# A change to a kernel

A Trainium2 kernel in raw Bass. Each change is traced through the code before it is run; then its result is given, and at the end why.

## The inputs

From the reference program:

~~~python
D_MODEL = 1024
BATCH = 1
SEQ = 2048
DEPTH = 1
DEC_BATCH = 8
DEC_SEQ = 16
PAST_LEN = 1024
CHUNK = 64
N_META = 16
Q_BLOCK = 128
H_A = 8
DH_A = 64
H_I = 4
D_IDX = 64
TOPK_MAX = 256
H_B = 4
DH_B = 64
DV_B = 2 * DH_B
D_MIX = H_A * DH_A + H_B * DV_B
D_FF = 4 * D_MODEL
SPLITS = (H_A * DH_A, DH_A, DH_A, H_I * D_IDX, D_IDX, H_I, H_B * 2 * DH_B, H_B * 2 * DH_B, H_B * DV_B)
D_IN = H_A * DH_A + 2 * DH_A + H_I * D_IDX + D_IDX + H_I + 2 * H_B * 2 * DH_B + H_B * DV_B
EPS = 1e-6
kernel_name = "hybrid_dsa_diffattn_streaming_step"
_drawn_inputs = setup_inputs
def setup_inputs(seed: int = 0) -> dict:
    key = jax.random.key(seed)
    ks = jax.random.split(key, 24)
    f32 = jnp.float32
    nrm = lambda k, s, sc: jax.random.normal(k, s, f32) * sc
    return {
        'x_prompt': nrm(ks[0], (BATCH, SEQ, D_MODEL), 1.0),
        'x_sample': nrm(ks[1], (DEC_BATCH, DEC_SEQ, D_MODEL), 1.0),
        'cache_a_k': nrm(ks[2], (DEPTH, DEC_BATCH, PAST_LEN, DH_A), 1.0),
        'cache_a_v': nrm(ks[3], (DEPTH, DEC_BATCH, PAST_LEN, DH_A), 1.0),
        'cache_a_idx_k': nrm(ks[4], (DEPTH, DEC_BATCH, PAST_LEN, D_IDX), 1.0),
        'cache_b_k': nrm(ks[5], (DEPTH, DEC_BATCH, PAST_LEN, H_B, 2, DH_B), 1.0),
        'cache_b_v': nrm(ks[6], (DEPTH, DEC_BATCH, PAST_LEN, H_B, DV_B), 1.0),
        'meta_tokens': nrm(ks[7], (N_META, D_MODEL), 1.0),
        'attn_norm_g': 1.0 + nrm(ks[8], (DEPTH, D_MODEL), 0.02),
        'w_in': nrm(ks[9], (DEPTH, D_MODEL, D_IN), D_MODEL ** -0.5),
        'idx_k_norm_g': 1.0 + nrm(ks[10], (DEPTH, D_IDX), 0.02),
        'idx_k_norm_b': nrm(ks[11], (DEPTH, D_IDX), 0.02),
        'lambda_q1': nrm(ks[12], (DEPTH, DH_B), 0.1),
        'lambda_k1': nrm(ks[13], (DEPTH, DH_B), 0.1),
        'lambda_q2': nrm(ks[14], (DEPTH, DH_B), 0.1),
        'lambda_k2': nrm(ks[15], (DEPTH, DH_B), 0.1),
        'subln_g': 1.0 + nrm(ks[16], (DEPTH, DV_B), 0.02),
        'w_o': nrm(ks[17], (DEPTH, D_MIX, D_MODEL), D_MIX ** -0.5),
        'mlp_norm_g': 1.0 + nrm(ks[18], (DEPTH, D_MODEL), 0.02),
        'w_up': nrm(ks[19], (DEPTH, D_MODEL, D_FF), D_MODEL ** -0.5),
        'w_down': nrm(ks[20], (DEPTH, D_FF, D_MODEL), D_FF ** -0.5),
        'final_norm_g': 1.0 + nrm(ks[21], (D_MODEL,), 0.02),
    }
def setup_inputs(seed=0):
    import zlib
    import numpy as np
    out = dict(_drawn_inputs(seed))
    spreads = {}
    factors = {'lambda_q2': 8.0,
     'subln_g': 5.308,
     'mlp_norm_g': 3.489,
     'final_norm_g': 7.623,
     'idx_k_norm_b': 2.766}
    for name, (base, spread) in spreads.items():
        noise = np.random.default_rng([zlib.crc32(name.encode()), seed]).standard_normal(out[name].shape)
        drawn = base * np.exp(spread * noise) if base else spread * noise
        out[name] = __import__('jax').numpy.asarray(drawn.astype(out[name].dtype))
    for name, factor in factors.items():
        out[name] = (out[name] * factor).astype(out[name].dtype)
    return out
~~~

## The kernel

This version passes the check below. Parts that the changes do not touch are left out, as marked.

~~~python
from contextlib import ExitStack
from dataclasses import dataclass
import numpy as np
import concourse.bass as bass
from concourse import mybir
F32 = mybir.dt.float32
F32R = mybir.dt.float32r
ALU = mybir.AluOpType
ACT = mybir.ActivationFunctionType
AX = mybir.AxisListType
ds = bass.ds
P = 128
D_MODEL, D_FF = 1024, 4096
N_META, SEQ, CHUNK = 16, 2048, 64
DEC_BATCH, DEC_SEQ, PAST = 8, 16, 1024
TOPK = 256
H_A, H_I, H_B, DH, DV_B = 8, 4, 4, 64, 128
EPS = 1e-6
LAM_INIT = 0.2
PT = SEQ // P
NT = PT + 1
ROWS = N_META + NT * P
PKEYS = N_META + SEQ
SKEYS = PAST + DEC_SEQ
DC = D_MODEL // P
KM = 2 + 2 * H_B
# ... lines 27 to 31 left out
QBLK = QM // 2
# ... lines 33 to 35 left out
HALF = PT // 2
# ... lines 37 to 43 left out
def project_keys(nc, xT, x, w, gain, ident, kn_gb, z_out, t_out, rinv):
# ... lines 45 to 49 left out
    NG = len(tgroups)
# ... lines 51 to 54 left out
    with ExitStack() as ctx:
        def sb(name, shape, dt=F32):
            return ctx.enter_context(nc.sbuf_tensor(tag + name, shape, dt))
        def sem(name):
            sems.append(nc.alloc_semaphore(tag + name))
            return sems[-1]
# ... lines 61 to 186 left out
        def _(pe):
            flat = stack[:, :, :, :].rearrange("p a b c -> p (a b c)")
            def products(n, par, b):
                a, size = banks[b]
                rows = rows_of(n)
                if after(n, 1):
                    pe.wait_ge(s_z, n * NB + (b + 1 - NB))
                for c in range(DC):
                    mm = chunk(n, par, b, c)
                mm.then_inc(s_acc, 1)
# ... lines 197 to 352 left out
def project_queries(nc, xT, w, gain, scale, rinv, kT, kv, qT, qS, scores, bounds, rows):
    TG = 512
    L = 1024
# ... lines 356 to 362 left out
    halves = [-(-n // L) for n in n_of]
    tiles = [t for a, size in GROUPS[:-1] for t in range(a // P, (a + size) // P) if t > 0]
# ... lines 365 to 374 left out
    with ExitStack() as ctx:
        def sb(name, shape, dt=F32):
            return ctx.enter_context(nc.sbuf_tensor("q" + name, shape, dt))
        def sem(name):
            sems.append(nc.alloc_semaphore("q" + name))
            return sems[-1]
# ... lines 381 to 426 left out
        TURNS = (1, 4, 7)
# ... lines 428 to 446 left out
        def _(sp):
# ... lines 448 to 478 left out
            def store(s):
# ... lines 480 to 631 left out
        def _(dve):
# ... lines 633 to 643 left out
            def add_scores(u):
# ... lines 645 to 656 left out
                else:
                    dve.wait_ge(s_ia, u + 1 - halves[t])
# ... lines 659 to 730 left out
def select_step(dve, s_sel, base, k, S, D, table, junk, v, powers, widths, n, given=None, by_sign=lambda h: False,
                at=None):
# ... lines 733 to 810 left out
def picking_plan(sections, act_tiles, act_rows, dve_tiles, dve_rows, lag, early=0):
    act_plan, dve_plan, order = [], [], []
    act_i = act_h = dve_i = dve_h = 0
    bisected, closed = {("early", i): -1 for i in range(early)}, {}
    closing, mask_free = None, 0
    for s, (turns, slots) in enumerate(sections):
# ... lines 817 to 826 left out
        for _ in range(slots):
            if closing is None and mask_free <= s:
                ready = [key for key in bisected if key not in closed and (key[0] == "dve" or bisected[key] < s)]
                if ready:
                    closing = (min(ready, key=lambda key: (bisected[key], key)), 0)
                    order.append(closing[0])
            if closing is not None:
                (kind, i), part = closing
                dve.append((kind, i, "close", part))
                closing = ((kind, i), part + 1)
                if part + 1 == len(CLOSE_PARTS):
                    closed[kind, i] = s
                    closing, mask_free = None, s + lag
# ... lines 840 to 893 left out
def closing_plan(sections, turns, early, lag):
    act_plan, dve_plan, order = [], [], []
    turns = list(turns)
    bisected, closed = {("early", i): -1 for i in range(early)}, {}
    closing, mask_free = None, 0
    for s, (count, slots) in enumerate(sections):
# ... lines 900 to 905 left out
        for _ in range(slots):
            if closing is None and mask_free <= s:
                ready = [key for key in bisected if key not in closed and bisected[key] < s]
                if ready:
                    closing = (min(ready, key=lambda key: (bisected[key], key)), 0)
                    order.append(closing[0])
            if closing is not None:
                (kind, i), part = closing
                dve.append((kind, i, part))
                closing = ((kind, i), part + 1)
                if part + 1 == len(CLOSE_PARTS):
                    closed[kind, i] = s
                    closing, mask_free = None, s + lag
# ... lines 919 to 921 left out
def act_bisect(act, chain, i, h, powers, bounds):
# ... lines 923 to 926 left out
    if h == 0:
        act.wait_ge(chain.s_load[r], 16 * (i // len(chain.S) + 1))
        act.activation(widths[:, :], powers[:, :], ACT.Copy, scale=bounds[:, t:t + 1]).then_inc(chain.s_pick, 1)
    act.wait_ge(chain.s_pick, base + count_step(h, 1))
    act.activation(chain.junk[:, 0:n], chain.row(i), ACT.Sign, bias=mid if h else 0.0, scale=-1.0,
                   accum_out=cnt).then_inc(chain.s_pick, 1)
    if h == HALVINGS - 1:
        return
    act.wait_ge(chain.s_pick, base + count_step(h, 1) + 1)
    act.activation(step, cnt, ACT.Sign, bias=chain.limits[:, t:t + 1], scale=-1.0).then_inc(chain.s_pick, 1)
    act.wait_ge(chain.s_pick, base + count_step(h, 1) + 2)
    if h == 0:
        act.activation(mid, step, ACT.Copy, scale=widths[:, 1:2]).then_inc(chain.s_pick, 1)
    else:
        act.activation(mid, step, ACT.Identity, bias=mid, scale=widths[:, h + 1:h + 2]).then_inc(chain.s_pick, 1)
def dve_bisect(dve, chain, i, h, powers, bounds):
    n, t, r = chain.keys(i), chain.tiles[i], i % len(chain.S)
    if h == 0:
        dve.wait_ge(chain.s_load[r], 16 * (i // len(chain.S) + 1))
        if i > 0:
            dve.wait_ge(chain.s_pick, i * BISECT)
    first = 0 if h == 0 else count_step(h, 1)
# ... lines 949 to 963 stand in the diff
        select_step(dve, s_close, 0, 0, chain.row(i), D[:, 0:n], None, None, chain.v[r], None, chain.widths[r][:, :],
                    n, None, lambda h: by_sign, count_step(HALVINGS - 1, SEL_FIRST) + 1 + k)
def load_row(engine, chain, i, scores):
    t, n = chain.tiles[i], chain.keys(i)
    engine.dma_start(chain.row(i), scores[t * P:(t + 1) * P, 0:n]).then_inc(chain.s_load[i % len(chain.S)], 16)
def hand_over(engine, chain, i, D, s_close, s_store, closed, scores, masks):
    t, n = chain.tiles[i], chain.keys(i)
    engine.wait_ge(s_close, (closed + 1) * CLOSE)
    engine.dma_start(masks[t * P:(t + 1) * P, 0:n], D[:, 0:n]).then_inc(s_store, 16)
    if i + len(chain.S) < len(chain.tiles):
        load_row(engine, chain, i + len(chain.S), scores)
# ... lines 975 to 1002 left out
class Floor:
    def __init__(self, nc, base):
        self.nc, self.base, self.next, self.top, self.at = nc, base, 0, 0, {}
    def place(self, name, shape, dt=F32):
# ... lines 1007 to 1009 left out
        self.next += size
        self.top = max(self.top, self.next)
# ... lines 1012 to 1021 stand in the diff
    blk = [t + 2 for t in tiles]
    nearest = [P * (PT - 1 - t) for t in tiles]
    masked = [t > 0 for t in tiles]
    first_masked = 0 if masked[0] else 1
    halves = [-(-n // L) for n in n_of]
    groups = [-(-b // 4) for b in blk]
    KEYS = n_of[-1]
    XW = blk[-1] * P
    VG = groups[-1]
    NG = TN * JOBS
    SLOPE = SLOPE_A + [s for s in SLOPE_B for _ in range(2)]
    def applied(g):
        return g % JOBS < H_A or g % 2 == 1
    if True:
        def sb(name, shape, dt=F32):
            return floor.place(tag + name, shape, dt)
        def sem(name):
            return new_sem(tag + name)
        FAR = nearest[-1]
        K = sb("K", [P, KM - 1, KEYS], F32R)
        QA = [sb(f"QA{i}", [P, H_A, 2, P], F32R) for i in range(QR)]
        DA = [sb(f"DA{i}", [P, KEYS]) for i in range(2)]
        V = sb("V", [P, blk[-1], VCOLS])
        X = [sb(f"X{i}", [P, XW]) for i in range(XB)]
        QB = [sb(f"QB{i}", [P, 2 * H_B, 2, P], F32R) for i in range(QR)]
        DT = sb("DT", [P, PKEYS - FAR])
# ... lines 1048 to 1055 stand in the diff
        mx = sb("mx", [P, 4, 4])
        sm = sb("sm", [P, 4])
        ri = sb("ri", [P, 4])
# ... lines 1059 to 1061 left out
        LG = psum("LG", [P, 2, L])
        TP = [psum(f"TP{i}", [P, 4, P]) for i in range(2)]
        PV = [psum(f"PV{i}", [P, 512]) for i in range(2)]
        s_c = sem("s_c")
        s_ka = [sem(f"s_ka{t}") for t in range(TN)]
# ... lines 1067 to 1095 left out
        s_ft = sem("s_ft")
        s_fc = sem("s_fc")
        s_fs = sem("s_fs")
# ... lines 1099 to 1114 left out
        def bank_users():
            banks, bank_use = [], {}
# ... lines 1117 to 1134 left out
        bank_of, bank_use = bank_users()
        def run_sync(sp):
            def keys(t):
                a = n_of[t] - P if t else 0
                sp.dma_start(K[:, 0:1, a:n_of[t]].bitcast(F32), kT[:, 0:1, a:n_of[t]]).then_inc(s_ka[t], 16)
            def map_keys(t):
                a = n_of[t] - P if t else 0
                sp.dma_start(K[:, 1:KM - 1, a:n_of[t]].bitcast(F32), kT[:, 2:KM, a:n_of[t]]).then_inc(s_kb[t], 16)
            def queries(dst, t, first, maps, done):
                load_queries(sp, dst[t % QR][:, :, :, :].bitcast(F32), qT, first, maps // 2, T0 + t, done[t % QR])
            def values(c):
                a, b = 4 * c, min(4 * c + 4, blk[-1])
# ... lines 1147 to 1154 stand in the diff
                    sp.dma_start(QA[0][copy * DH:(copy + 1) * DH, :, :, :].bitcast(F32)
                                 .rearrange("d (h b) u q -> d h b (u q)", h=2)[:, :, part, :],
                                 qT[T0, :, part, :, :].rearrange("(h d) b u q -> d h b (u q)", h=2)).then_inc(done, 16)
                if part == first:
                    keys(0)
                    sp.dma_start(DT[:, nearest[0] - FAR:PKEYS - FAR], dist[:, nearest[0]:PKEYS]).then_inc(s_d0, 16)
            for dst, src in ((idn[:, :], ident), (DT[:, 0:nearest[0] - FAR], dist[:, FAR:nearest[0]]), (lam4, lambdas),
                             (gB[:, :], sub_g)):
                sp.dma_start(dst, src).then_inc(s_c, 16)
            for c in range(groups[0]):
# ... lines 1165 to 1185 left out
            sp.wait_ge(s_fs, 16 * TN)
# ... lines 1187 to 1222 left out
        def run_tensor(pe):
# ... lines 1224 to 1230 left out
            def logits_until(count):
                for g in range(used["logits"], min(count, NG)):
                    logits(g)
                used["logits"] = max(used["logits"], min(count, NG))
            def logits(g):
# ... lines 1236 to 1238 left out
                if m == 0:
                    pe.wait_ge(s_ka[t], 16)
# ... lines 1241 to 1260 left out
            def apply_pair(g):
# ... lines 1262 to 1270 left out
                def products(k):
                    if m == 0:
                        pe.wait_ge(s_v[k], 16)
                    if k == 0 and g >= 4:
                        pe.wait_ge(s_out, outputs_before(g - 2))
                    pe.wait_ge(s_pt, place(g + 1, k) + 1)
                    last = min(4 * k + 4, blk[t]) - 1
                    for j in range(4 * k, last + 1):
                        for r in range(2):
                            mm = pe.matmul(pv[r * DH:(r + 1) * DH, 0:P], V[:, j, 0:DH],
                                           PTr[place(g + r, k) % RING][:, j - 4 * k, :],
                                           start=(j == 0), stop=(j == blk[t] - 1), tile_position=(0, r * DH))
                            if j == last:
                                mm.then_inc(s_pvg, 1)
                for h in (g, g + 1):
                    transposes(h, 0)
                logits_until(g + 4)
                if groups[t] == 1 and m > 0:
                    fold(g - 2)
                for k in range(1, groups[t]):
                    for h in (g, g + 1):
# ... lines 1292 to 1300 stand in the diff
                a = DH + (m - H_A) // 2 * DV_B
                pv = PV[g // 2 % 2]
                def transposes(k):
                    bank = free_bank()
                    for j in range(4 * k, min(4 * k + 4, blk[t])):
                        tr = pe.transpose(bank[:, j - 4 * k, :], X[g % XB][:, j * P:(j + 1) * P], idn[:, :])
                    tr.then_inc(s_tr, 1)
                def products(k):
                    n = place(g, k)
                    if k == 0:
                        pe.wait_ge(s_out, outputs_before(g - 3))
                    pe.wait_ge(s_pt, n + 1)
                    for j in range(4 * k, min(4 * k + 4, blk[t])):
                        mm = pe.matmul(pv[:, 0:DV_B], PTr[n % RING][:, j - 4 * k, :], V[:, j, a:a + DV_B],
                                       start=(j == 0), stop=(j == blk[t] - 1))
                    mm.then_inc(s_pvg, 1)
                transposes(0)
                if m == H_A + 1:
                    fold(g - 3)
# ... lines 1320 to 1325 stand in the diff
                pe.wait_ge(s_fo, t + 1)
                for k in range(2):
                    bank = free_bank()
                    for j in range(4):
                        c = 4 * k + j
                        tr = pe.transpose(bank[:, j, :], O[t % 2][:, c * P:(c + 1) * P], idn[:, :])
                    tr.then_inc(s_ft, 1)
            pe.wait_ge(s_x0, 1)
            for i in range(WARM):
                pe.matmul(PV[0][:, :], X[0][:, 0:P], X[0][:, 0:512], start=True, stop=True)
            logits_until(FIRST - 1)
            pe.wait_ge(s_c, 64)
            for g in range(NG):
                t = g // JOBS
                if g % JOBS == 2 and t > 0:
                    finish(t - 1)
                if g % JOBS >= H_A:
# ... lines 1343 to 1349 stand in the diff
            finish(TN - 1)
        def run_scalar(act):
            def softmax(g):
                t = g // JOBS
                act.wait_ge(s_lx, halves_before(g + 1))
                if g >= 4:
                    act.wait_ge(s_ri, (g - 4) // 2 + 1)
                    if (g - 4) % JOBS >= H_A:
                        act.wait_ge(s_cf, combined_before(g - 3 + g % 2))
                k = halves[t] - 1
                act.activation(X[g % XB][:, 0:n_of[t]], X[g % XB][:, 0:n_of[t]], ACT.Exp,
                               bias=mx[:, g % 4, k:k + 1], scale=-1.0,
                               accum_out=sm[:, g % 4:g % 4 + 1]).then_inc(s_ex, 1)
            def copy(g, k):
# ... lines 1364 to 1367 left out
                if n >= RING:
                    act.wait_ge(s_pvg, n - RING + 1)
                act.activation(PTr[n % RING][:, 0:size, :], TP[bank_use[("p", n)] % 2][:, 0:size, :],
# ... lines 1371 to 1396 stand in the diff
            act.wait_ge(s_lam, 2)
            act.activation(lv[:, 2:4], lv[:, 0:2], ACT.Exp).then_inc(s_lam, 1)
            for g in range(NG):
# ... lines 1400 to 1409 left out
        def run_vector(dve):
            for i in range(XB):
                dve.memset(X[i][:, :], 0.0).then_inc(s_x0, 1)
            dve.wait_ge(s_x0, XB)
            def take(g):
# ... lines 1415 to 1417 left out
                if g >= XB:
                    if applied(g - XB):
                        dve.wait_ge(s_tr, turned(g - XB))
                    else:
                        dve.wait_ge(s_cb, combined_before(g - XB + 1))
# ... lines 1423 to 1425 left out
                for k in range(halves[t]):
                    h = halves_before(g) + k
                    a, b = k * L, min(n, k * L + L)
                    D = DA[t % 2][:, a:b] if picked else DT[:, nearest[t] - FAR + a:nearest[t] - FAR + b]
# ... lines 1430 to 1436 left out
            def invert_sums(g):
                i = g % 4
                dve.wait_ge(s_ex, g + 2)
                if g >= 4:
                    dve.wait_ge(s_out, outputs_before(g - 2))
                dve.reciprocal(ri[:, i:i + 2], sm[:, i:i + 2]).then_inc(s_ri, 1)
            def combine(g):
                n = n_of[g // JOBS]
                i, j = g % 4, combined_before(g)
                c = cf[:, j % 2:j % 2 + 1]
                dve.wait_ge(s_ri, g // 2 + 1)
                dve.tensor_scalar(c, sm[:, i:i + 1], lv[:, 5:6], ri[:, i + 1:i + 2], ALU.mult, ALU.mult)\
                    .then_inc(s_cf, 1)
                dve.wait_ge(s_cf, j + 1)
                x = X[(g + 1) % XB][:, 0:n]
                dve.scalar_tensor_tensor(x, x, c, X[g % XB][:, 0:n], ALU.mult, ALU.add).then_inc(s_cb, 1)
# ... lines 1453 to 1460 left out
            def output(g):
# ... lines 1462 to 1464 left out
                    i, a, size, b = g % 4, m * DH, DH, P + m % 2 * DH
                    dve.wait_ge(s_fold, folds_before(g - g % 2) + 1)
                else:
# ... lines 1468 to 1474 stand in the diff
                dve.wait_ge(s_out, outputs_before((t + 1) * JOBS))
                if t > 0:
# ... lines 1477 to 1479 left out
                for h in range(H_B):
                    o = O[t % 2][:, H_A * DH + h * DV_B:H_A * DH + (h + 1) * DV_B]
# ... lines 1482 to 1501 left out
            for i in range(2):
                dve.tensor_tensor_reduce(out=OM[:, i * DH:(i + 1) * DH], in0=lam4[:, 2 * i, :],
                                         in1=lam4[:, 2 * i + 1, :], scale=1.0, scalar=0.0,
# ... lines 1505 to 1511 left out
            for g in range(NG):
                t, m = divmod(g, JOBS)
# ... lines 1514 to 1525 stand in the diff
                    invert_sums(g)
                    if m >= H_A:
                        combine(g)
                if g > 0 and (m - 1) % JOBS > H_A and applied(g - 1):
# ... lines 1530 to 1534 left out
                if g - NG in (-6, -4, -2, -1):
# ... lines 1536 to 1548 left out
def attend_sample(nc, cache_ka, cache_kb, cache_va, cache_vb, kv, qS, dist, slopes, pick, spread, ident, lambdas,
                  sub_g, oA, oB, oT, hosted, scores, masks, bounds, rows):
    Q = DEC_SEQ
    B = DEC_BATCH
# ... lines 1553 to 1555 left out
    JOBS = 2 * B
# ... lines 1557 to 1559 left out
    PLAN = [(0, 10), (0, 5)] + [(2, 0)] * (B - 2) + [(5, 1)] * (2 * B) + [(4, 1)] * 2 + [(0, 2)] * (B - 2)
    TURNS = [(i, h) for a in range(0, len(hosted), 2) for h in range(HALVINGS) for i in (a, a + 1)]
    sems = []
    with ExitStack() as ctx:
        def sb(name, shape, dt=F32):
            return ctx.enter_context(nc.sbuf_tensor("s" + name, shape, dt))
        def sem(name):
            sems.append(nc.alloc_semaphore("s" + name))
            return sems[-1]
        KA = sb("KA", [P, B, SKEYS])
        KB = [sb(f"KB{i}", [P, H_B, SKEYS]) for i in range(2)]
# ... lines 1571 to 1580 left out
        DA = sb("DA", [P, SKEYS])
        DAr = sb("DAr", [P, SKEYS], F32R)
        DT = sb("DT", [P, SKEYS])
        X = [sb(f"X{i}", [P, XW]) for i in range(2)]
# ... lines 1585 to 1589 left out
        HD = [sb(f"HD{i}", [P, N_META + P * HALF]) for i in range(2)]
        O = KB[1][:, 0, 0:D_MODEL]
        SP = [PTr[i][:, :, :] for i in range(2)]
# ... lines 1593 to 1597 left out
        OT = X[1][:, 0:D_MODEL].rearrange("p (c q) -> p c q", c=DC)
        gB = sb("gB", [P, DV_B])
        lam4 = OAs[:, 0:4, :]
# ... lines 1601 to 1621 left out
        s_ka = [sem(f"s_ka{b}") for b in range(B)]
# ... lines 1623 to 1626 left out
        s_kn = sem("s_kn")
# ... lines 1628 to 1657 left out
        s_ft = sem("s_ft")
        s_fc = sem("s_fc")
        s_fs = sem("s_fs")
# ... lines 1661 to 1667 stand in the diff
                           *([sem(f"s_act{name}{t}") for t in hosted]
                             for name in ("load", "width", "count", "step", "mid"))),
              "early": rows}
        act_plan, dve_plan, closing, closed_in = closing_plan(PLAN, TURNS, len(rows.tiles), 0)
        def act_section(act, section):
            for i, h in act_plan[section]:
                k = TURNS.index((i, h))
                relay_count(act, on["act"], i, h, TURNS[k - 1] if k > 0 else None)
        def dve_section(dve, section):
            for kind, i, part in dve_plan[section]:
# ... lines 1678 to 1692 stand in the diff
            for dst, src in ((idn[:, :], ident), (ZK, kv[ROW:ROW + P, 0:KCOLS])):
                sp.dma_start(dst, src).then_inc(s_id, 16)
            for half in range(2):
# ... lines 1696 to 1705 stand in the diff
                             qS[0:ABLK, rows, :].rearrange("b d q -> d b q")).then_inc(s_qs, 16)
                for c in range(2):
                    sp.dma_start(QSB[c * DH:(c + 1) * DH, half * (H_B // 2):(half + 1) * (H_B // 2), :],
                                 qS[BBLK:QBLK, rows, :].rearrange("(j c) d q -> c d j q", c=2)[c]).then_inc(s_qs, 16)
            for b in range(2, B):
                sp.dma_start(KA[:, b, 0:PAST], cache_ka[b]).then_inc(s_ka[b], 16)
            for dst, src in ((SP[0], spread[:, 0:B // 2, :]), (SP[1], spread[:, B // 2:B, :]), (DT[:, :], dist), (sl[:, :], slopes), (gB[:, :], sub_g), (lam4, lambdas)):
                sp.dma_start(dst, src).then_inc(s_c, 16)
            def new_keys(b):
                sp.dma_start(KB[b % 2][:, :, PAST:SKEYS], KN[:, 1:5, b * Q:(b + 1) * Q]).then_inc(s_kb[b % 2], 16)
            def stream_keys(b):
                i = b % 2
                if b >= 2:
                    sp.wait_ge(s_qk, b - 1)
                sp.dma_start(KB[i][:, :, 0:PAST], cache_kb[b]).then_inc(s_kb[i], 16)
                if b >= 2:
                    new_keys(b)
            def stream_values(b):
                i = b % 2
                if b == 0:
                    sp.wait_ge(s_z, 5)
                if b >= 2:
                    sp.wait_ge(s_pvg, GROUPS * (b - 1))
                sp.dma_start(VB[i][:, 0:PAST // P, :],
                             cache_vb[b].rearrange("(j p) v -> p j v", p=P)).then_inc(s_vb[i], 16)
# ... lines 1731 to 1749 stand in the diff
                        sp.dma_start(VA[:, c, 0:PAST // P, :],
                                     cache_va[c].rearrange("(j p) v -> p j v", p=P)).then_inc(s_va, 16)
                        sp.dma_start(VA[0:Q, c, PAST // P, :],
                                     kv[ROW + c * Q:ROW + (c + 1) * Q, KCOLS:KCOLS + DH]).then_inc(s_va, 16)
# ... lines 1754 to 1764 left out
            sp.dma_start(O[:, 0:H_A * DH], oA).then_inc(s_ol, 16)
            sp.wait_ge(s_fc, 2)
            sp.dma_start(oT[:, :, PT * P:NT * P], OT).then_inc(s_fs, 16)
            sp.wait_ge(s_fs, 16)
        @block.gpsimd
        def _(pool):
# ... lines 1771 to 1778 left out
            for section in range(B):
                pool_section(pool, section)
            for g in range(JOBS):
                for section in range(B + 2 * g, B + 2 * g + 2) if g < B else (2 * B + g,):
                    pool_section(pool, section)
                if g == B + 3:
                    pool.wait_ge(s_half, 1)
                    pool.wait_ge(s_fq, H_B)
# ... lines 1787 to 1794 stand in the diff
            for j in range(5):
                tr = pe.transpose(PV[j // 4][:, (j % 4) * P:(j % 4 + 1) * P], ZK[:, j * P:(j + 1) * P], idn[:, :])
# ... lines 1797 to 1799 left out
            def scores(c):
                pe.wait_ge(s_kt2, 2 * c + 2)
                pe.wait_ge(s_ka[2 * c], 16)
                pe.wait_ge(s_ka[2 * c + 1], 16)
# ... lines 1804 to 1824 left out
            def logits(g):
                kind, b = divmod(g, B)
# ... lines 1827 to 1847 left out
            def apply(g):
                kind, b = divmod(g, B)
# ... lines 1850 to 1860 left out
                def products(k):
                    n = g * GROUPS + k
                    if k == 0 and g >= 2:
                        pe.wait_ge(s_out, g - 1)
                    pe.wait_ge(s_pt, n + 1)
                    for j in range(4 * k, min(4 * k + 4, NB)):
                        if kind == 0:
                            for h in range(H_B):
                                r = slice(h * 2 * Q, (h + 1) * 2 * Q)
                                mm = pe.matmul(PV[g % 2][r, 0:DV_B], PTr[n % 3][:, j % 4, r],
                                               VB[b % 2][:, j, h * DV_B:(h + 1) * DV_B],
                                               start=(j == 0), stop=(j == NB - 1), tile_position=(0, h * 2 * Q))
                        else:
                            mm = pe.matmul(PV[g % 2][:, 0:DH], PTr[n % 3][:, j % 4, :], VA[:, b, j, :],
                                           start=(j == 0), stop=(j == NB - 1))
                    mm.then_inc(s_pvg, 1)
                if g == 0:
                    pe.wait_ge(s_kn, 2)
# ... lines 1879 to 1892 left out
            for k, landed in ((1, s_fo), (0, s_ol)):
# ... lines 1894 to 1897 left out
                tr.then_inc(s_ft, 1)
        @block.scalar
        def _(act):
            def softmax(g):
                act.wait_ge(s_nm, g + 1)
                kind = g // B
                act.activation(X[g % 2][:, 0:SKEYS], X[g % 2][:, 0:SKEYS], ACT.Exp,
                               bias=nm[:, g % 2:g % 2 + 1], scale=sl[:, 1 - kind:2 - kind],
                               accum_out=sm[:, g % 2:g % 2 + 1]).then_inc(s_ex, 1)
# ... lines 1907 to 1926 left out
            act.activation(KN[:, 0:4, :].rearrange("p j q -> p (j q)"), PV[0][:, :], ACT.Copy).then_inc(s_kn, 1)
            act.activation(KN[:, 4, :], PV[1][:, 0:P], ACT.Copy).then_inc(s_kn, 1)
            act.wait_ge(s_kn, 2)
            for b in range(B):
                act.activation(KA[:, b, PAST:SKEYS], KN[:, 0, b * Q:(b + 1) * Q], ACT.Copy).then_inc(s_kt2, 1)
# ... lines 1932 to 1950 left out
            for i, k in enumerate((1, 0)):
                act.wait_ge(s_ft, i + 1)
# ... lines 1953 to 1955 left out
        def _(dve):
# ... lines 1957 to 1993 left out
            dve.wait_ge(s_kn, 2)
            def take(g):
                kind = g // B
# ... lines 1997 to 2010 left out
            def output(g):
                kind, b = divmod(g, B)
# ... lines 2013 to 2086 left out
def feed_forward(nc, floor, regions, att, new_sem, tag, first, sizes, x, oT, w_o, w_up, w_down, gain, final_g, y,
                 hosted=(), scores=None, masks=None, bounds=None):
# ... lines 2089 to 2098 left out
    if True:
        room = {name: [a, b] for name, a, b, names in regions}
        home = {tensor: name for name, a, b, names in regions for tensor in names}
        def sb(name, shape, dt=F32):
            region = room[home.get(name, "spare")]
            floor.next = region[0]
            tensor = floor.place(tag + name, shape, dt)
            region[0] = floor.next
            assert region[0] <= region[1], (name, home.get(name), region)
            return tensor
        def sem(name):
            return new_sem(tag + name)
# ... lines 2111 to 2165 left out
        def chain(name, tiles, rows):
# ... lines 2167 to 2172 left out
        if hosted:
# ... lines 2174 to 2176 left out
            D = sb("D", [P, PKEYS])
            s_pow = sem("s_pow")
            s_bd = sem("s_bd")
            s_close = sem("s_close")
            s_store = sem("s_store")
            on = {"act": chain("a", hosted[0], 2), "dve": chain("d", hosted[1], 1)}
            act_plan, dve_plan, closing, closed_in = picking_plan(
                ([(1, 1)] * OW + ([(0, 0), (0, 1), (1, 1), (1, 1)] + [(1, 1), (2, 1)] * 2) * UPS) * len(sizes),
                len(hosted[0]), 2, len(hosted[1]), 1, 3)
        def act_section(act, section):
            for i, h in act_plan[section] if hosted else ():
                if i == 0 and h == 0:
                    act.wait_ge(att.stored, 16 * HALF)
# ... lines 2190 to 2200 left out
        def groups(engine, group):
# ... lines 2202 to 2258 left out
        def load_o(pool, g, t):
# ... lines 2260 to 2263 left out
            pool.dma_start(TR[t % 2][:, :, :], oT[:, :, token(g, t):token(g, t) + P]).then_inc(s_o[t % 2], 16)
        def prepare(pool):
# ... lines 2266 to 2273 left out
            pool.wait_ge(*att.heads_queried)
            load_o(pool, 0, 0)
            load_o(pool, 0, 1)
        def run_gpsimd(pool):
# ... lines 2278 to 2287 left out
            pool.wait_ge(att.stored, 16 * HALF)
# ... lines 2289 to 2318 left out
            if hosted:
                pool.wait_ge(s_store, 16 * len(closing))
# ... lines 2321 to 2325 left out
        def out_product(pe, g, nt, t, h):
# ... lines 2327 to 2332 left out
            if g == 0 and u == 4:
                pe.wait_ge(*att.outputs)
                pe.wait_ge(*att.transposed)
# ... lines 2336 to 2347 left out
        def first_product(pe):
            pe.wait_ge(*att.taken)
# ... lines 2350 to 2425 left out
        def high_part(act, i):
            if i < 2:
                act.wait_ge(*att.first_maps_read)
                w_high(act, 0, 0, i)
            else:
                act.wait_ge(*att.keys_read)
                o_high(act, 0, i - 2)
        def run_scalar(act):
# ... lines 2434 to 2442 left out
            def group(g, nt, final):
# ... lines 2444 to 2449 left out
                def h_square(t):
                    act.wait_ge(att.stored, 16 * HALF)
# ... lines 2452 to 2454 left out
                if hosted and g == 0:
                    act.wait_ge(s_bd, 16)
                    act.wait_ge(s_pow, HALVINGS + len(hosted[0]))
# ... lines 2458 to 2533 left out
        def run_vector(dve):
# ... lines 2535 to 2544 left out
            if hosted:
                dve.wait_ge(s_bd, 16)
                dve.wait_ge(s_pow, HALVINGS + len(hosted[0]))
# ... lines 2548 to 2648 left out
def prompt_part(nc, tags, tiles, sizes, kT, kv, qT, masks, dist, ident, lambdas, sub_g, oT, x, w_o, w_up, w_down,
                gain, final_g, y, hosted=(), scores=None, bounds=None):
    sems = []
    with ExitStack() as ctx:
        def new_sem(name):
            sems.append(nc.alloc_semaphore(name))
            return sems[-1]
        def psum(name, shape):
            return ctx.enter_context(nc.psum_tensor(tags[0] + name, shape, F32))
# ... lines 2658 to 2665 stand in the diff
        values = floor.start_of(a + "V")
        early = ["W_raw0", "W_raw1"], ["W_hi0", "W_lo0"], ["A_hi", "A_lo"]
        if hosted:
# ... lines 2669 to 2680 left out
        mlp, made = feed_forward(nc, floor, regions, att, new_sem, tags[1], tiles[0], sizes, x, oT, w_o, w_up, w_down,
# ... lines 2682 to 2705 left out
FIRST = [4, 5, 6]
EARLY = [1, 7, 2, 3]
LATE = [15, 9, 14, 10, 13], [12, 11, 8]
def streaming_step(nc, xT, x, w_keys, w_queries, attn_gain, q_scale, idx_norm, ident, p_dist, s_dist, slopes, pick,
# ... lines 2710 to 2712 left out
    kT = nc.dram_tensor("kT", (P, KM, ROWS), F32).ap()
    qT = nc.dram_tensor("qT", (PT, P, QBLK, 2, P), F32).ap()
    qS = nc.dram_tensor("qS", (QBLK, P, P), F32).ap()
    rinv = nc.dram_tensor("rinv", (ROWS, 1), F32).ap()
    scores = nc.dram_tensor("scores", (SEQ, PKEYS), F32).ap()
    masks = nc.dram_tensor("masks", (SEQ, PKEYS), F32).ap()
    bounds = nc.dram_tensor("bounds", (P, PT), F32).ap()
    oA = nc.dram_tensor("oA", (P, H_A * DH), F32).ap()
    oB = nc.dram_tensor("oB", (P, 2 * H_B * DV_B), F32).ap()
    oT = nc.dram_tensor("oT", (P, DC, tokens), F32).ap()
    project_keys(nc, xT, x, w_keys, attn_gain, ident, idx_norm, kv, kT, rinv)
    with ExitStack() as ctx:
        def sb(name, shape):
            return ctx.enter_context(nc.sbuf_tensor("e" + name, shape, F32))
        rows = Relay(FIRST, [sb(f"S{t}", [P, N_META + P * (t + 1)]) for t in FIRST], [sb(f"v{t}", [P, 8]) for t in FIRST],
                     [sb(f"w{t}", [P, HALVINGS]) for t in FIRST], None, [], [], [], [], [])
# ... lines 2729 to 2735 left out
def kernel(**inputs):
# ... lines 2737 to 2790 left out
    kv_out = nc.dram_tensor("kv", (ROWS, KVW), F32, kind="ExternalOutput").ap()
# ... lines 2792 to 2794 left out
    y, kv = result["y"], result["kv"]
# ... lines 2796 to 2804 left out
~~~

## The check

Each version is built for the chip and then run in the instruction-level simulator with its race detector on. The run must end, and the outputs must be finite and agree with the reference within bounds. A version can fail by a data race, a semaphore race, a deadlock, NaN or inf, wrong values, a read of memory that it has not written, or a refusal by the build. The simulator fills memory that was never written with NaN and refuses most reads of bytes that still belong to an earlier tile. The race detector takes semaphore waits and drains, with what follows from them, as order. Queue order serves between TensorE's matmuls and transposes, except in the row-tile case below; on another engine it does not order a compute instruction's write after an earlier compute instruction's read, whatever the distance. It also counts as data races, when nothing orders them, two engines on one PSUM bank and 32-partition quadrant, reads included; two matmuls from different row tiles of one tiling mode into one bank and quadrant; and two Pool instructions in which different Q7 cores both read or both write the same 16 partitions, the cores being counted from each operand's start partition. A wait on an engine's compute instruction covers its earlier compute instructions. Most reads of SBUF or PSUM bytes last written under another tensor's name are refused, padding included.

## Change 1, to the kernel above

~~~diff
--- before.py
+++ after.py
@@ -949,15 +949,15 @@
     for k in range(first, min(count_step(h, 1) + SEL_EACH, BISECT)):
         select_step(dve, chain.s_pick, i * BISECT, k, chain.row(i), None, None, chain.junk[:, 0:n], chain.v[r],
                     powers[:, :], chain.widths[r][:, :], n, bounds[:, t:t + 1])
-def dve_close(dve, chain, i, part, D, s_close, s_store, closed, by_sign):
+def dve_close(dve, chain, i, part, D, s_close, s_store, closed, by_sign, ring=1):
     n, r = chain.keys(i), i % len(chain.S)
     if part == 0:
         if chain.s_pick is not None:
             dve.wait_ge(chain.s_pick, (i + 1) * BISECT)
         if closed > 0:
             dve.wait_ge(s_close, closed * CLOSE)
-        if closed > 0 and s_store is not None:
-            dve.wait_ge(s_store, 16 * closed)
+        if closed >= ring:
+            dve.wait_ge(s_store, 16 * (closed // ring))
     for k in CLOSE_PARTS[part]:
         if k > 0:
             dve.wait_ge(s_close, closed * CLOSE + k)
@@ -1012,10 +1012,11 @@
         return tensor
     def start_of(self, name):
         return self.at[name][0]
-def attend_prompt(nc, floor, psum, new_sem, tag, tiles, kT, kv, qT, masks, dist, ident, lambdas, sub_g, oT, then):
+def attend_prompt_pairs(nc, floor, psum, new_sem, tag, tiles, kT, kv, qT, masks, dist, ident, lambdas, sub_g, oT,
+                        then):
     JOBS = QM - H_I
     L = 1024
-    XB, FIRST, WARM, RING = 4, 4, 4, 4
+    XB, FIRST, WARM, RING = 4, 4, 4, 6
     T0, TN = tiles[0], len(tiles)
     QR = 2 if T0 == 0 else 1
     n_of = [N_META + P * (t + 1) for t in tiles]
@@ -1048,8 +1049,8 @@
         PTr = [sb(f"PTr{i}", [P, 4, P]) for i in range(RING)]
         OM = ES = sb("ES", [P, P])
         O = [sb(f"O{i}", [P, D_MODEL]) for i in range(2)]
-        OT = sb("OT", [P, DC, P])
-        lam4 = OT[:, 0:2, :].rearrange("p c (a d) -> p (c a) d", d=DH)
+        OT = [o[:, :].rearrange("p (c q) -> p c q", q=P) for o in O]
+        lam4 = O[1][:, 0:4 * DH].rearrange("p (a d) -> p a d", d=DH)
         gB = sb("gB", [P, DV_B])
         lv = sb("lv", [P, 8])
         half = sb("half", [P, 4])
@@ -1147,8 +1148,10 @@
                 sp.dma_start(V[:, a:b, :], kv[a * P:b * P, KCOLS:KV].rearrange("(b p) v -> p b v", p=P))\
                     .then_inc(s_v[c], 16)
             def store(t):
+                if t > 0:
+                    sp.wait_ge(s_fs, 16 * t)
                 sp.wait_ge(s_fc, 2 * t + 2)
-                sp.dma_start(oT[:, :, (T0 + t) * P:(T0 + t + 1) * P], OT[:, :, :]).then_inc(s_fs, 16)
+                sp.dma_start(oT[:, :, (T0 + t) * P:(T0 + t + 1) * P], OT[t % 2]).then_inc(s_fs, 16)
             first, rest = (slice(0, 1), slice(1, ABLK))
             for part, done in ((first, s_q0), (rest, s_qa[0])):
                 for copy in range(2):
@@ -1292,9 +1295,12 @@
                         transposes(h, k)
                     if k == 1 and m > 0:
                         fold(g - 2)
-                    products(k - 1)
+                    if k % 2 == 0:
+                        products(k - 2)
+                        products(k - 1)
                 logits_until(g + 5)
-                products(groups[t] - 1)
+                for k in range((groups[t] - 1) // 2 * 2, groups[t]):
+                    products(k)
             def apply(g):
                 t, m = divmod(g, JOBS)
                 pe.wait_ge(s_cb, combined_before(g))
@@ -1320,6 +1326,8 @@
                 for k in range(1, groups[t]):
                     transposes(k)
                     products(k - 1)
+                    if k == 1 and m == H_A + 1:
+                        logits_until(g + 4)
                 logits_until(g + 5)
                 products(groups[t] - 1)
             def finish(t):
@@ -1343,7 +1351,7 @@
                     if applied(g):
                         apply(g)
                     else:
-                        logits_until(g + (4 if g % JOBS == H_A and halves[t] > 2 else 5))
+                        logits_until(g + (4 if g % JOBS == H_A else 5))
                 elif g % 2 == 0:
                     apply_pair(g)
             then().first_product(pe)
@@ -1371,26 +1379,22 @@
                                ACT.Copy).then_inc(s_pt, 1)
             def take_pair(g):
                 t = g // JOBS
-                for k in range(max(groups[t], 3)):
-                    if k in (1, 2) and g + 1 + k < NG:
-                        softmax(g + 1 + k)
+                for k in range(max(groups[t], 4)):
+                    if k in (1, 3) and g + 2 + k // 2 < NG:
+                        softmax(g + 2 + k // 2)
                     if k < groups[t]:
                         copy(g, k)
                         copy(g + 1, k)
             def take(g):
                 t = g // JOBS
+                if g + 2 < NG:
+                    softmax(g + 2)
                 for k in range(groups[t] if applied(g) else 0):
-                    if k == 2 and g + 2 < NG:
-                        softmax(g + 2)
                     copy(g, k)
-                if (groups[t] <= 2 or not applied(g)) and g + 2 < NG:
-                    softmax(g + 2)
             def finish(t):
-                if t > 0:
-                    act.wait_ge(s_fs, 16 * t)
                 for k in range(2):
                     act.wait_ge(s_ft, 2 * t + k + 1)
-                    act.activation(OT[:, 4 * k:4 * k + 4, :], TP[bank_use[("f", 2 * t + k)] % 2][:, :, :],
+                    act.activation(OT[t % 2][:, 4 * k:4 * k + 4, :], TP[bank_use[("f", 2 * t + k)] % 2][:, :, :],
                                    ACT.Copy).then_inc(s_fc, 1)
             softmax(0)
             softmax(1)
@@ -1468,7 +1472,7 @@
                     i, a, size, b = g % 4 - 1, H_A * DH + (m - H_A) // 2 * DV_B, DV_B, 0
                     dve.wait_ge(s_pvg, turned(g))
                 if m == 0 and t > 1:
-                    dve.wait_ge(s_ft, 2 * (t - 1))
+                    dve.wait_ge(s_fs, 16 * (t - 1))
                 dve.tensor_scalar(O[t % 2][:, a:a + size], PV[g // 2 % 2][:, b:b + size], ri[:, i:i + 1], None,
                                   ALU.mult).then_inc(s_out, 1)
             def finish(t):
@@ -1514,12 +1518,15 @@
                 first = m >= H_A and halves[t] > 1
                 if m % 2 == 0 and 0 < m <= H_A:
                     sum_up(g - 2)
-                if m % 2 == 0 and first:
+                if m % 2 == 0 and m > H_A and first:
                     invert_sums(g)
                     combine(g)
                 if m % 2 == 1 and 0 < m - 1 <= H_A:
                     output(g - 3)
                     output(g - 2)
+                if m == H_A - 1 and halves[t] > 1:
+                    invert_sums(g + 1)
+                    combine(g + 1)
                 if g + 3 < NG:
                     take(g + 3)
                 if m % 2 == 0 and not first:
@@ -1661,7 +1668,7 @@
         bd = sb("bd", [P, PT])
         s_bd = sem("s_bd")
         s_close = sem("s_close")
-        s_store = [sem(f"s_store{j}") for j in range(len(hosted) + len(rows.tiles))]
+        s_store = [sem(f"s_store{i}") for i in range(2)]
         on = {"act": Relay(hosted, [sb(f"actS{t}", [P, N_META + P * (t + 1)]) for t in hosted],
                            [sb(f"actv{t}", [P, 8]) for t in hosted], [sb(f"actw{t}", [P, HALVINGS]) for t in hosted],
                            sb("actjunk", [P, N_META + P * (max(hosted) + 1)], mybir.dt.int8),
@@ -1678,15 +1685,13 @@
                 if part == 0 and kind == "act":
                     dve.wait_ge(on["act"].s_count[i], HALVINGS)
                 j = closing.index((kind, i))
-                if part == 0 and j >= 2:
-                    dve.wait_ge(s_store[j - 2], 16)
-                dve_close(dve, on[kind], i, part, HD[j % 2], s_close, None, j, True)
+                dve_close(dve, on[kind], i, part, HD[j % 2], s_close, s_store[j % 2], j, True, 2)
         def pool_section(pool, section):
             for i, h in act_plan[section]:
                 relay_move(pool, on["act"], i, h, powers, bd)
             for j, (kind, i) in enumerate(closing):
-                if closed_in[j] == section and section >= 2:
-                    hand_over(pool, on[kind], i, HD[j % 2], s_close, s_store[j], j, scores, masks)
+                if closed_in[j] == section:
+                    hand_over(pool, on[kind], i, HD[j % 2], s_close, s_store[j % 2], j, scores, masks)
         block = ctx.enter_context(nc.Block())
         @block.sync
         def _(sp):
@@ -1696,10 +1701,10 @@
                 rows = slice(half * DH, half * DH + DH)
                 sp.dma_start(QS[DH:P, half * (H_I // 2):(half + 1) * (H_I // 2), :],
                              qS[ABLK:BBLK, rows, :].rearrange("b d q -> d b q")).then_inc(s_qi, 16)
+            sp.dma_start(KA[:, 0, 0:PAST], cache_ka[0]).then_inc(s_ka[0], 16)
+            sp.dma_start(KA[:, 1, 0:PAST], cache_ka[1]).then_inc(s_ka[1], 16)
             for r in range(2):
                 sp.dma_start(PK[r * DH:(r + 1) * DH, :], pick).then_inc(s_ws0, 16)
-            for b in range(2):
-                sp.dma_start(KA[:, b, 0:PAST], cache_ka[b]).then_inc(s_ka[b], 16)
             for half in range(2):
                 rows = slice(half * DH, half * DH + DH)
                 sp.dma_start(QS[0:DH, half * (H_A // 2):(half + 1) * (H_A // 2), :],
@@ -1731,19 +1736,13 @@
                 sp.dma_start(VB[i][0:Q, PAST // P, :],
                              kv[ROW + b * Q:ROW + (b + 1) * Q, KCOLS + DH:KV]).then_inc(s_vb[i], 16)
             stream_keys(0)
-            stream_keys(1)
-            sp.wait_ge(s_kn, 2)
-            new_keys(0)
-            new_keys(1)
-            stream_values(0)
-            stream_values(1)
-            for j, (kind, i) in enumerate(closing):
-                if closed_in[j] < 2:
-                    hand_over(sp, on[kind], i, HD[j % 2], s_close, s_store[j], j, scores, masks)
-            stream_keys(2)
-            for b in range(2, B):
+            for b in range(B):
                 if b + 1 < B:
                     stream_keys(b + 1)
+                if b == 0:
+                    sp.wait_ge(s_kn, 2)
+                    new_keys(0)
+                    new_keys(1)
                 stream_values(b)
                 if b >= B // 2:
                     for c in range(2 * b - B, 2 * b - B + 2):
@@ -1787,8 +1786,8 @@
                     pool.tensor_scalar(fs[:, 4:8], fs[:, 0:4], 1.0 / DV_B, EPS, ALU.mult, ALU.add).then_inc(s_fe, 1)
                     pool.wait_ge(s_fe, 1)
                     pool.tensor_tensor(fs[:, 4:8], fs[:, 4:8], half[:, :], ALU.pow).then_inc(s_fr, 1)
-            for store in s_store:
-                pool.wait_ge(store, 16)
+            for i in range(2):
+                pool.wait_ge(s_store[i], 16 * ((len(closing) + 1 - i) // 2))
         @block.tensor
         def _(pe):
             pe.wait_ge(s_id, 32)
@@ -2658,8 +2657,9 @@
         floor = Floor(nc, -(-nc.sbuf_base // 32) * 32)
         limit = nc.sbuf_usable_end - floor.base
         entry = []
-        att = attend_prompt(nc, floor, psum, new_sem, tags[0], tiles, kT, kv, qT, masks, dist, ident, lambdas, sub_g,
-                            oT, lambda: entry[0])
+        attend = attend_prompt_pairs
+        att = attend(nc, floor, psum, new_sem, tags[0], tiles, kT, kv, qT, masks, dist, ident, lambdas, sub_g, oT,
+                     lambda: entry[0])
         a = tags[0]
         keys, spare = floor.start_of(a + "K"), floor.top
         first_queries, distances = floor.start_of(a + "QA0"), floor.start_of(a + "DA0")
~~~

### Trace

1. Hunks in diff order.
- `dve_close`: new `ring=1`. The store wait becomes `closed >= ring` with `16 * (closed // ring)`.
- `attend_prompt` is renamed, and `RING` goes from 4 to 6.
- `OT` becomes views of `O[0]`/`O[1]`; `lam4` moves into `O[1]`.
- `store(t)` waits `s_fs, 16 * t` and reads `OT[t % 2]`.
- `apply_pair`: products are issued two groups at a time.
- `apply`: an extra `logits_until(g + 4)` at `m == H_A + 1`. At job 8 the bound is always `g + 4`.
- Scalar: the softmaxes move, and `finish` loses its `s_fs` wait.
- Vector `output`: `s_ft` wait becomes `s_fs, 16 * (t - 1)`.
- Vector loop: job 8's `invert_sums`/`combine` move to job 7 when `halves[t] > 1`.
- Sample: two store semaphores, every `hand_over` on Pool, KA loads before PK, plain key/value stream loop.
- `prompt_part` calls the renamed function.

2. `dve_close`. With ring 1, `closed` = 1 waits 16 and `closed` = 2 waits 32, as before. With ring 2 and `s_store[j % 2]`: j = 0, 1 wait for nothing; j = 2 waits 16 on semaphore 0; j = 3 waits 16 on semaphore 1; j = 4 waits 32 on semaphore 0. `HD[j % 2]` has had exactly `j // 2` earlier stores, so each wait covers them all. Could two stores be in flight on one semaphore? `hand_over` j + 2 waits `s_close, (closed + 1) * CLOSE`, whose last step follows the Vector wait for store j. They are ordered. The final Pool wait is `(len + 1 - i) // 2`: for the 7 closings that gives 4 and 3, which matches.

3. Space. `PTr` grows by two [P, 4, P] tiles: 2 × 2048 = 4096 bytes per partition. The removed `OT` is 8 × 128 × 4 = 4096 bytes. The total is unchanged, and `gB` and later tensors keep their place. `O` moves up 4096 bytes. Which regions the feed-forward lays over these names is in left-out lines.

4. `OT` over `O`. Scalar writes `OT[t % 2][:, 4k:4k+4]`, which is columns 512k to 512k+511, after `s_ft, 2 * t + k + 1`. The transposes for that k read the same columns, `c = 4 * k + j`. Half 0 may be overwritten while half 1 is still being transposed, but the columns are disjoint. Vector's reads of `O` precede `s_fo`, which TensorE awaits. The store waits `s_fc, 2 * t + 2`.

Reuse: tile 2 writes `O[0]` first at job 0, after `s_fs` ≥ 16 (tile 0 stored); tile 3 waits for 32. Does 16 · t mean the first t stores? `store(t)` waits `s_fs, 16 * t` before issuing, so only one store is in flight. The removed Scalar wait guarded the single buffer; the Vector wait now guards each of the two.

5. `lam4` in `O[1]`: 4 · 64 = 256 columns, loaded by DMA under the same name. Tile 1 overwrites `O[1]` with no wait of its own. Are the reduce reads ordered ahead? Scalar waits `s_lam, 2` before `lv[:, 2:4]`, and its Exp increments `s_lam` again. `combine` uses `lv[:, 5:6]`, derived from that Exp; the Vector waits between them are left out. `combine` for tile 0 precedes tile 1's outputs, so the order follows if `lv` itself is computed behind its producer, as it must be.

6. Ring of 6 in `apply_pair`. Products issued by group count:
- 1 group: tail range(0, 1).
- 2: tail 0, 1.
- 3: loop at k = 2 gives 0, 1; tail 2.
- 4: loop 0, 1; tail 2, 3.
- 5: loop 0, 1 and 2, 3; tail 4.

Each is issued once and in place order. Copy n waits `s_pvg, n - 5`, which is product n − 6 finished, the former holder of slot n % 6.

Deadlock? With 5 groups, transposes k = 0..2 fill local slots 0..5, and those copies need only earlier jobs' products. Products 0, 1 release slots 0..3, and k = 3, 4 are local slots 6..9, needing products 0..3. Six slots are enough. The transpose order is untouched, so TP bank use is unchanged.

7. Logits before the delayed tail. `logits_until(g + 5)` issues job g + 4. With three halves (t = 15, n = 2064) its third half needs the first half of `take(g + 4)`, in Vector iteration g + 1. That take needs the turn of job g, and all transposes are already issued. The outputs ahead of it, g − 2 and g − 1, need `fold(g - 2)`, issued at k = 1. Scalar copies need at most products already issued. No cycle.

8. Scalar order. `take_pair` runs softmax(g + 2) at k = 1 and softmax(g + 3) at k = 3; `max(groups, 4)` guarantees both. softmax(g + 3) needs `take(g + 3)` in Vector iteration g and logits issued after `transposes(h, 0)`; neither needs Scalar copies beyond k = 0.

`take` now runs softmax(g + 2) first. At job 9 it needs job 11's logits: TensorE issues them at job 8, since `logits_until(g + 4)` includes 11. At job 11, job 13's logits come at the end of `apply` 9. At job 15, the next tile's job 1 comes at the end of `apply` 13. All are issued before the copies that follow the softmax.

9. `combine` at job 7. `invert_sums(8)` waits softmax 9, which Scalar runs in `take_pair(6)` after copies k ≤ 2. Those need transposes through k = 2 and at most the earlier products; `fold(4)` needs `sum_up(4)` from Vector iteration 6. Job 9's own `take` is in iteration 6. Then `take(10)` follows; for three halves TensorE asks for it only in `logits_until(g + 5)` of pair 6, after all its transposes. No cycle.

`ri[:, 0:2]` was last read by outputs 4 and 5, emitted just above, and the wait `outputs_before(g - 2)` covers them. Is `cf[j % 2]` free? Its previous reader, job 12 of the tile before, is covered by the `s_cb` wait in this tile's `take(0)`. Job 8's old place is excluded by `m > H_A`; one-half tiles still reach it through `not first`. `s_ri` order stays 6, 8, 10.

10. Job 8's bound of `g + 4` leaves job 12's logits to `apply` 9: at k = 1, or at its end when there is one group. At k = 1 with three halves, `take(12)` is in Vector iteration 9, behind outputs 6 and 7, whose `fold(6)` follows `transposes(0)`. It is already issued.

11. Sample stream. For b = 0: keys 1, wait `s_kn`, new keys, values 0. For b = 1: keys 2, which wait `s_qk, 1`, then values 1. `logits(0)` does not use VB[1], so values 1 still arrive. From b = 2 the sequence is the old one. KA before PK adds no wait.

12. Early closings. Sections 0 and 1 have slots 10 and 5 and no Scalar turns, and early rows have three tiles and three `S`, so no reload. Closing j = 2 waits Pool's store 0. Would Pool be stuck before it? Its opening lines are left out; nothing printed shows a wait there on later Vector work. Pool sections 0..7, 8..23 and 24..31 cover all 32 plan entries, so each closing is handed over once.

13. Weighing. No fault is met in the printed lines. The riskiest new access is Scalar's write of `OT[t % 2]` over `O`, closed by `act.wait_ge(s_ft, 2 * t + k + 1)` before it and `dve.wait_ge(s_fs, 16 * (t - 1))` before reuse. What remains open is the hidden Pool preamble and the feed-forward's overlay of the moved `O`. The forecast is a pass.

Verdict before the run: it passes the check (chance of passing: 77 in 100).

### Result

The version passed the check.

## Why change 1 passed

A near version failed with a semaphore race:

~~~text
SemaphoreRace: DVE (I-17202) waits for semaphore $152 ps_fs >= 16, which can be met by SP (I-7812) (incremented it to 16) and also by SP (I-7820) (incremented it to 32): on hardware the wait may pass after either.
~~~

From that version to this one:

~~~diff
--- before.py
+++ after.py
@@ -1149,4 +1149,6 @@
                     .then_inc(s_v[c], 16)
             def store(t):
+                if t > 0:
+                    sp.wait_ge(s_fs, 16 * t)
                 sp.wait_ge(s_fc, 2 * t + 2)
                 sp.dma_start(oT[:, :, (T0 + t) * P:(T0 + t + 1) * P], OT[t % 2]).then_inc(s_fs, 16)
~~~

The easiest place to break is the reuse of `O` as the store buffer. The old Scalar `finish` waited `s_fs, 16 * t` before writing `OT`. The `s_fc` count that released `store(t)` therefore already implied that the earlier stores had landed. The change removes that wait and adds `dve.wait_ge(s_fs, 16 * (t - 1))`, which must mean that the store of tile t − 2 is done.

What keeps this right is `sp.wait_ge(s_fs, 16 * t)` in `store(t)`: it keeps one store in flight, so the count 16 can come only from store 0.

The near version differs by that wait alone. Its message says that Vector's wait for 16 can be met by either of two SP increments. These are likely stores 0 and 1, with the waiter likely tile 2's first `output`. Nothing there ordered store 1 behind store 0.

The rule is in the message. The Trainium skill's DMA page gives the chip side: a DMA's semaphore is raised by up to 16 engines separately, so two DMAs in flight on one semaphore can fill a count before the first has landed. On a chip, tile 2 could then overwrite `O[0]` while store 0 still reads it (not run).

The trace in hindsight. The forecast was right. Step 4 decided it: it asked whether the count names the first t stores and closed on "only one store is in flight", the very wait that the near version lacks. Step 13 names the consumer wait as the closing line, which holds only with step 4's.



Recounted: 4096 bytes each way; ten places over six slots for five groups; 32 plan sections.

Step 5 guessed that `lv` is "computed behind its producer, as it must be", since those waits are left out. Step 12 rested on Pool's left-out opening lines, and step 3 left the feed-forward's overlay open. The pass settles all three for the simulator.

To carry over. When a change removes a wait that also kept successive DMAs on one semaphore apart, check that each remaining count can be reached only by the DMAs it stands for, by ordering each later issue behind the previous completion or behind the wait for that count.
